# A change to a kernel

A Trainium2 kernel in raw Bass for eight cores. Each change is traced through the code before it is run; then its result is given, and at the end why.

## The inputs

From the reference program:

~~~python
D_MODEL = 2048
BATCH = 8
SEQ = 2048
DEPTH = 1
MEM_LEN = 256
NORM_EPS = 1e-6
MIX_WIDTH = D_MODEL
POOL_WIDTH = MIX_WIDTH // 2
POOL_WINDOWS = (2, 4, 8, 16)
POOL_GROUP = POOL_WIDTH // len(POOL_WINDOWS)
RWKV_WIDTH = MIX_WIDTH - POOL_WIDTH
RWKV_HEAD = 64
RWKV_HEADS = RWKV_WIDTH // RWKV_HEAD
GN_EPS = 64e-5
DECAY_LORA = max(32, int(round(1.8 * RWKV_WIDTH ** 0.5 / 32)) * 32)
AAA_LORA = max(32, int(round(1.8 * RWKV_WIDTH ** 0.5 / 32)) * 32)
GATE_LORA = max(32, int(round(0.6 * RWKV_WIDTH ** 0.8 / 32)) * 32)
SHIFT_COLS = 3 * RWKV_WIDTH + DECAY_LORA + AAA_LORA + GATE_LORA
IN_COLS = POOL_WIDTH + SHIFT_COLS
XATTN_HEADS = 4
XATTN_HEAD_DIM = D_MODEL // XATTN_HEADS
MOE_GROUPS = 4
MOE_EXPERTS_PER_GROUP = 4
MOE_EXPERTS = MOE_GROUPS * MOE_EXPERTS_PER_GROUP
MOE_TOPK = 2
MOE_FF = D_MODEL // 4
kernel_name = "hybrid_pool_rwkv7_memxattn_hmoe"
def setup_inputs(seed: int = 0) -> dict:
    key = jax.random.key(seed)
    ks = iter(jax.random.split(key, 40))
    f32 = jnp.float32
    L, D, C = DEPTH, D_MODEL, RWKV_WIDTH
    def nrm(shape, scale):
        return jax.random.normal(next(ks), shape, f32) * scale
    def gain(shape, base=1.0):
        return base + 0.02 * jax.random.normal(next(ks), shape, f32)
    def unif(shape, lo, hi):
        return jax.random.uniform(next(ks), shape, f32, lo, hi)
    return {
        'x': nrm((BATCH, SEQ, D), 1.0),
        'mem': nrm((BATCH, MEM_LEN, D), 1.0),
        'norm_mix_g': gain((L, D)),
        'w_in': nrm((L, D, IN_COLS), D ** -0.5),
        'pool_w': nrm((L, len(POOL_WINDOWS), POOL_GROUP, POOL_GROUP), POOL_GROUP ** -0.5),
        'pool_scale': gain((L, POOL_WIDTH)),
        'rwkv_mu': unif((L, SHIFT_COLS), 0.0, 1.0),
        'rwkv_w0': unif((L, C), -6.5, -1.5),
        'rwkv_w2': nrm((L, DECAY_LORA, C), 0.5 * DECAY_LORA ** -0.5),
        'rwkv_a0': nrm((L, C), 0.1),
        'rwkv_a2': nrm((L, AAA_LORA, C), AAA_LORA ** -0.5),
        'rwkv_g2': nrm((L, GATE_LORA, C), GATE_LORA ** -0.5),
        'rwkv_k_k': gain((L, C), 0.85),
        'rwkv_k_a': gain((L, C)),
        'rwkv_r_k': nrm((L, RWKV_HEADS, RWKV_HEAD), 0.1),
        'rwkv_ln_w': gain((L, C)),
        'rwkv_ln_b': nrm((L, C), 0.02),
        'w_out': nrm((L, MIX_WIDTH, D), MIX_WIDTH ** -0.5),
        'norm_xattn_g': gain((L, D)),
        'norm_mem_g': gain((L, D)),
        'xattn_w_q': nrm((L, D, D), D ** -0.5),
        'xattn_w_kv': nrm((L, D, 2 * D), D ** -0.5),
        'xattn_w_o': nrm((L, D, D), D ** -0.5),
        'norm_ffn_g': gain((L, D)),
        'moe_w_group': nrm((L, D, MOE_GROUPS), D ** -0.5),
        'moe_b_group': nrm((L, MOE_GROUPS), 0.01),
        'moe_w_expert': nrm((L, D, MOE_EXPERTS), D ** -0.5),
        'moe_b_expert': nrm((L, MOE_EXPERTS), 0.01),
        'moe_w_gate': nrm((L, MOE_EXPERTS, D, MOE_FF), D ** -0.5),
        'moe_w_up': nrm((L, MOE_EXPERTS, D, MOE_FF), D ** -0.5),
        'moe_w_down': nrm((L, MOE_EXPERTS, MOE_FF, D), MOE_FF ** -0.5),
        'norm_final_g': gain((D,)),
    }
~~~

## The kernel

This version passes the check below. Parts that the changes do not touch are left out, as marked.

~~~python
import heapq
import numpy as np
import concourse.bass as bass
import concourse.mybir as mybir
from concourse.bass_utils import run_bass_kernel_spmd
from contextlib import ExitStack
F32 = mybir.dt.float32
BF16 = mybir.dt.bfloat16
I32 = mybir.dt.int32
AF = mybir.ActivationFunctionType
ALU = mybir.AluOpType
AX = mybir.AxisListType
IOA = bass.IndirectOffsetOnAxis
D = 2048
# ... lines 15 to 17 left out
CDEC = float(np.exp(-0.5))
WORDS = 53140
# ... lines 20 to 42 left out
    def next(self):
        b = self.b[self.i % len(self.b)]
        self.i += 1
        return b.fresh()
# ... lines 47 to 51 left out
class Sched:
    ENG = ("pe", "act", "dve", "pool", "sp")
    def __init__(self, nc, es, pre="", nslots=None):
# ... lines 55 to 58 left out
        self.slots = {e: [es.enter_context(nc.semaphore(f"{pre}d_{e}{i}")) for i in range(n)] for e, n in nslots.items()}
        self.ops = []
        self.regions = []
    def op(self, eng, fn, dur, R=(), W=(), P=(), tbl=None, nbytes=0, after=(), bias=0.0, mode=None):
        o = Op()
        o.eng, o.fn, o.dur, o.tbl, o.bytes, o.bias, o.mode = eng, fn, dur, tbl, nbytes, bias, mode
# ... lines 65 to 89 left out
    def mm(self, items, R=(), W=(), P=(), pre=None, **kw):
# ... lines 91 to 121 left out
        for items, R in steps:
# ... lines 123 to 129 left out
    def act(self, out, in_, func, R=(), W=(), P=(), **kw):
        n = fsz(in_)
        dur = (192 + 0.758 * n) if in_.space == "PSUM" else (203 + 0.833 * n)
        for v in kw.values():
            if not isinstance(v, float):
                dur += 60
        return self.op("act", lambda e: e.activation(out=out, in_=in_, func=func, **kw), dur, R, W, P, tbl=TBL.get(func))
    def tt(self, out, a, b, op, R=(), W=(), P=(), eng="dve", after=()):
        n = fsz(out)
        ps = "PSUM" in (a.space, b.space)
        fast = out.dtype == BF16 and a.dtype == BF16 and b.dtype == BF16
        dur = self._dve(n, ps, fast) * (1.6 if eng == "pool" else 1)
        return self.op(eng, lambda e: e.tensor_tensor(out=out, in0=a, in1=b, op=op), dur, R, W, P, after=after)
    def stt(self, out, a, s, b, op0, op1, R=(), W=(), P=(), eng="dve"):
        n = fsz(out)
        dur = self._dve(n, "PSUM" in (a.space, b.space), False) * (1.6 if eng == "pool" else 1)
        return self.op(eng, lambda e: e.scalar_tensor_tensor(out=out, in0=a, scalar=s, in1=b, op0=op0, op1=op1), dur, R, W, P)
# ... lines 147 to 154 left out
    def cp(self, out, a, R=(), W=(), P=(), eng="dve"):
# ... lines 156 to 160 left out
    def red(self, out, a, op, R=(), W=(), P=()):
        return self.op("dve", lambda e: e.tensor_reduce(out=out, in_=a, axis=AX.X, op=op), 60 + 1.23 * fsz(a), R, W, P)
    def memset(self, out, v, W=(), P=(), eng="dve"):
        return self.op(eng, lambda e: e.memset(out, v), 60 + 0.5 * fsz(out), (), W, P)
    def dma(self, eng, out, in_, R=(), W=(), P=(), **kw):
        n = 1
        for s in out.shape:
            n *= s
        nb = n * sum(4 if a.dtype == F32 else 2 for a in (out, in_) if a.space == "DRAM")
        extra = {k: kw.pop(k) for k in list(kw) if k not in ("after", "bias")}
        return self.op(eng, lambda e: e.dma_start(out=out, in_=in_, **extra), 550.0 if eng == "pool" else 60.0, R, W, P, nbytes=nb, **kw)
# ... lines 172 to 178 left out
    def part(self, off, n):
        b = self.alloc(off, n)
        b.a = self.big[:, off:off + n]
        return b
# ... lines 183 to 271 left out
    def emit(self):
# ... lines 273 to 278 left out
        for o in order:
# ... lines 280 to 319 left out
            if not isinstance(r, list):
# ... lines 321 to 324 left out
        self.final = [(self.sem[e], cnt[e]) for e in self.ENG if cnt[e]] + [(s, v) for s, v, _ in slot_n.values()]
        self.ops = []
    def all_sems(self):
        return list(self.sem.values()) + [s for v in self.slots.values() for s in v]
# ... lines 329 to 332 left out
class Al:
    def __init__(self, S, big, start, end):
        self.S, self.big, self.top, self.end = S, big, start, end
    def _b(self, w):
        b = self.S.alloc(self.top, w)
        a = self.big[:, self.top:self.top + w]
        self.top += w
        assert self.top <= self.end, (self.top, self.end)
        return b, a
    def f32(self, n):
        b, a = self._b(n)
        b.a = a
        return b
    def bf16(self, n):
        b, a = self._b((n + 1) // 2)
        b.a = a.bitcast(BF16)[:, 0:n]
        return b
    def f32s(self, k, n):
        return Ring([self.f32(n) for _ in range(k)])
    def bf16s(self, k, n):
        return Ring([self.bf16(n) for _ in range(k)])
def r3(ap, a):
    return ap.rearrange("p (a b) -> p a b", a=a)
# ... lines 356 to 361 stand in the diff
NCST = 932
QT = 512
YB = 2
HS = [slice(0, 64), slice(64, 128)]
def bc(ap, shape, dim):
    return ap.unsqueeze(dim).to_broadcast(shape)
def build(stop=99, fallback=True):
    nc = bass.Bass("TRN2", target_bir_lowering=False)
    def din(name, shape):
        return nc.dram_tensor(name, list(shape), F32, kind="ExternalInput").ap()
    def dint(name, shape, dt=BF16):
        return nc.dram_tensor(name, list(shape), dt, kind="Internal").ap()
    x = din("x", [T, D])
    mem = din("mem", [256, D])
    w_rkv = din("w_rkv", [24, 128, 2048])
    w_pl = din("w_pl", [8, 128, 2048])
    w_lo = din("w_lo", [128, 16 * 288])
# ... lines 379 to 382 left out
    w_out = din("w_out", [D, D])
    w_qT = din("w_qT", [D, D])
    w_kv = din("w_kv", [32, 128, 2048])
    w_o = din("w_o", [D, D])
# ... lines 387 to 389 left out
    wu_l = din("wu_l", [16, 4, 128, 2048])
    wd_l = din("wd_l", [16, 4, 128, 2048])
    gB = din("gB", [4, 128, D])
    gcol = din("gcol", [128, 64])
    pvd = din("pv", [128, NPV])
# ... lines 395 to 401 stand in the diff
    vod = dint("vod", [128, 8, D])
    wec = [dint(n, [16, 4, 128, 2112])[:, :, :, 0:2048] for n in ("wgc", "wuc", "wdc")]
    wel = (wg_l, wu_l, wd_l)
    with ExitStack() as es:
        S = Sched(nc, es)
# ... lines 407 to 413 stand in the diff
        mSI, mL = al.bf16(128), al.bf16(64)
        rmask = al.bf16(QT)
# ... lines 416 to 426 stand in the diff
            S.dma(eng, b.a, cst[:, CST[key]:CST[key] + n], W=[b], **({"allow_slow_non_contiguous": True} if n == 1 else {}))
        ld(identb, "ident", 128, "pool")
        S.dma("sp", pv.a[:, 0:NPV], pvd, P=[pv])
        ld(blk1, "blk1", 128)
        ld(cent, "cent", 64, "pool")
        ld(i64b, "i64", 64, "pool")
        ld(mSI, "mSI", 128, "pool")
        ld(mL, "mL", 64, "pool")
# ... lines 435 to 448 stand in the diff
        pvR.w = pv.p[0]
        S.ts(pvs("nmu", 27), pv.a[:, PV["mu_rkv"]:PV["mu_rkv"] + 27], -1.0, ALU.mult, 1.0, ALU.add, R=[pvR], P=[pv])
        S.ts(pvs("nw0", 16), pv.a[:, PV["w0"]:PV["w0"] + 16], -1.0, ALU.mult, R=[pvR], P=[pv])
        S.ts(pvs("omka", 8), pvs("k_a", 8), -1.0, ALU.mult, 1.0, ALU.add, R=[pvR], P=[pv])
        for nm, v in (("one", 1.0), ("tiny", 1e-24), ("epsg", 64e-5), ("epsn", 1e-6)):
            S.memset(pvs(nm, 1), v, P=[pv])
        def pvc(name, j=0):
            c = PV[name] + j
            return pv.a[:, c:c + 1]
        m = Al(S, big, CONST_W, WORDS)
# ... lines 459 to 465 stand in the diff
        stg = m.bf16s(2, 512)
# ... lines 467 to 473 stand in the diff
        pooled = m.bf16s(3, QT)
        lo1r, sg1r, sg2r = m.bf16s(2, QT), m.bf16s(2, QT), m.bf16s(2, QT)
        lw, lv, g2a, g2b = m.bf16(1024), m.bf16(1024), m.bf16(1024), m.bf16(1024)
        shb, pbb = m.f32(32), m.f32(128)
        shq, pbq = [Buf() for _ in range(27)], [Buf() for _ in range(8)]
# ... lines 479 to 482 left out
        a_ = Al(S, big, WORDS - 3 * D, WORDS)
        first = [a_.f32(D) for _ in range(3)]
# ... lines 485 to 493 left out
        def rstd_from(st):
            S.act(st.a[:, 1:2], st.a[:, 0:1], AF.Ln, R=[st, pv], P=[st], scale=1.0 / D, bias=pvc("epsn"))
            return S.act(st.a[:, 2:3], st.a[:, 1:2], AF.Exp, R=[st], P=[st], scale=-0.5)
        def evac(dst, ps, R, W=(), P=()):
# ... lines 498 to 501 left out
        def transposes(srcs, dst3, R, W=(), P=(), ring=None):
# ... lines 503 to 506 left out
        def norm_tile(src, xt, g0, dst3, dbuf):
            xt.fresh()
            st = sts.next()
            S.dma("sp", xt.a, src, W=[xt])
            S.act(dst3, r3(xt.a, 16), AF.Square, R=[xt], P=[st, dbuf], accum_out=st.a[:, 0:1])
            jk = S.ops[-1]
            rstd_from(st)
            S.act(xt.a, xt.a, AF.Copy, R=[xt, st], W=[xt], scale=st.a[:, 2:3])
            for q in range(4):
                b = pr.next()
                S.mm([(b.a[:, j * 128:(j + 1) * 128], xt.a[:, (q * 4 + j) * 128:(q * 4 + j + 1) * 128], identf.a, True, True, dict(is_transpose=True)) for j in range(4)], R=[xt, identf], W=[b])
                S.tt(dst3[:, q * 4:q * 4 + 4], r3(b.a, 4), bc(gc.a[:, g0 + q * 4:g0 + q * 4 + 4], [128, 4, 128], 2), ALU.mult, R=[b, gc], P=[dbuf], after=[jk])
        hn = {}
        def st_norm(i):
# ... lines 521 to 527 stand in the diff
        S.memset(g2b.a, 0.0, W=[g2b])
        for b_ in sg2r.b:
            S.memset(b_.a, 0.0, W=[b_])
        S.memset(shb.a, 0.0, W=shq)
        S.memset(pbb.a, 0.0, W=pbq)
        S.dma("pool", lw.a[0:64, :], w2, P=[lw])
        S.dma("pool", lv.a[64:128, :], a2, P=[lv])
        S.dma("pool", g2a.a, g2[0:128, :], W=[g2a])
# ... lines 536 to 542 stand in the diff
        GLr = [m.f32s(3, 8) for _ in range(8)]
        Zc, Sc = [m.f32(64) for _ in range(8)], [m.bf16(64) for _ in range(8)]
        bonr = m.f32s(2, QT)
        NBr, KBr = m.bf16s(2, 1024), m.bf16s(2, 1024)
        TVr, TBr, TKr = [m.bf16s(2, QT) for _ in range(3)]
        TTr = m.bf16s(1, QT)
        Wp = m.bf16s(2, 1024)
        Np = m.bf16s(2, QT)
        Zr, Sb = m.f32s(2, 64), m.bf16s(4, 64)
        ysq = m.f32(QT)
        mixr = m.bf16s(3, QT)
        M_TOP = m.top
        def proj(wb, n, tq):
            b = pr.next()
            hnT = r3(hn[tq].a, 16)
# ... lines 558 to 569 stand in the diff
            S.stt(z.a[0:n, :], b.a[0:n, :], nmu, q.a[0:n, 0:QT], ALU.mult, ALU.add, R=[b, q, pv], W=[z])
            S.cp(c, q.a[0:n, QT:QT + 1], R=[q], W=[shq[j]])
        def wload(src):
# ... lines 573 to 579 stand in the diff
            lo1, sg1, sg2 = lo1q[tq], sg1q[tq], sg2q[tq]
# ... lines 581 to 587 stand in the diff
                if bi == 0:
                    S.act(lo1.a[64:128, :], z.a[64:128, :], AF.Copy, R=[z], P=[lo1])
                    S.act(z.a[0:64, :], z.a[0:64, :], AF.Exp, R=[z], W=[z], scale=-2.0)
                    S.act(z.a[0:64, :], z.a[0:64, :], AF.Ln, R=[z, pv], W=[z], bias=pvc("one")[0:64])
                    S.act(z.a[0:64, :], z.a[0:64, :], AF.Exp, R=[z], W=[z], scale=-1.0)
                    S.ts(lo1.a[0:64, :], z.a[0:64, :], 2.0, ALU.mult, -1.0, ALU.add, R=[z], P=[lo1])
                else:
                    dst = (sg1, sg2)[bi - 1]
                    S.act(z.a[0:n, :], z.a[0:n, :], AF.Exp, R=[z], W=[z], scale=-1.0)
                    S.act(z.a[0:n, :], z.a[0:n, :], AF.Ln, R=[z, pv], W=[z], bias=pvc("one")[0:n])
                    S.act(dst.a[0:n, :], z.a[0:n, :], AF.Exp, R=[z], W=[dst], scale=-1.0)
        def pool_piece(k, st_):
            tq, r = k
            gi, cc = divmod(r, 2)
            w = (2, 4, 8, 16)[gi]
            st_ = st_.setdefault(tq, {})
            if cc == 0:
                st_["pw"] = pwr.next()
                S.dma("pool", r3(st_["pw"].a, 2), pool_w[gi].rearrange("(c p) d -> p c d", p=128), W=[st_["pw"]])
            if tq % 2 == 0:
                pws[r] = wload(w_pl[r])
            b = proj(pws[r], 128, tq)
# ... lines 610 to 612 left out
            S.act(p.a[:, 16:16 + QT], b.a, AF.Copy, R=[b], P=[p])
            S.cp(pc, p.a[:, QT:QT + 16], R=[p], W=[pbq[r]])
            src, sh, n = p, 1, 0
            while sh < w:
                dst = (pta, ptb)[n % 2]
                lo = 2 * sh - 1
                S.tt(dst.a[:, lo:16 + QT], src.a[:, lo:16 + QT], src.a[:, lo - sh:16 + QT - sh], ALU.add, R=[src], W=[dst])
                src, sh, n = dst, sh * 2, n + 1
            po = pooled.next()
            S.stt(po.a, src.a[:, 16:16 + QT], 1.0 / w, p.a[:, 16:16 + QT], ALU.mult, ALU.subtract, R=[src, p], W=[po])
            if tq == 0:
                o = (pta, ptb)[n % 2]
                S.tt(o.a[:, 0:16], src.a[:, 16:32], rcnt.a[:, gi * 16:(gi + 1) * 16], ALU.mult, R=[src, rcnt], W=[o])
                S.tt(po.a[:, 0:16], o.a[:, 0:16], p.a[:, 16:32], ALU.subtract, R=[o, p], W=[po])
            st_.setdefault("po", {})[cc] = po
            if cc == 1:
                pw3 = r3(st_["pw"].a, 2)
                for db in range(2):
                    b = pr.next()
                    S.mm([(b.a, pw3[:, c, db * 128:(db + 1) * 128], st_["po"][c].a, c == 0, c == 1) for c in range(2)],
# ... lines 633 to 640 stand in the diff
        units = [dict(hp=h, q=q) for q, h in order]
        uw = {}
        marks = []
        def st_proj(u):
            U = units[u]
            hp, q = U["hp"], U["q"]
            if q % 2 == 0:
                uw[hp] = [wload(w_rkv[t * 8 + hp]) for t in (1, 0, 2)]
            for i, t in enumerate((1, 0, 2)):
                b = proj(uw[hp][i], 128, q)
                z = zr[t].next()
                shifted(b, 128, t, t * 8 + hp, pvc("mu_rkv", t * 8 + hp), pvc("nmu", t * 8 + hp), z)
                U["rkv"[t]] = z
        def st_prep(u):
            U = units[u]
            hp, q = U["hp"], U["q"]
            cs = slice(hp * 128, (hp + 1) * 128)
            k, r, v = U["k"], U["r"], U["v"]
            for t, lx, bias in ((tS, lw, "nw0"), (tA, lv, "na0")):
                b = pr.next()
                S.mm([(b.a, lx.a[:, cs], lo1q[q].a, True, True)], R=[lx, lo1q[q]], W=[b])
                S.act(t.a, b.a, AF.Exp, R=[b, pv], W=[t], scale=-1.0, bias=pvc(bias, hp))
                S.act(t.a, t.a, AF.Ln, R=[t, pv], W=[t], bias=pvc("one"))
                S.act(t.a, t.a, AF.Exp, R=[t], W=[t], scale=-1.0)
            S.op("dve", lambda e: e.tensor_tensor_scan(out=tC.a, data0=rmask.a, data1=tS.a, initial=0.0, op0=ALU.mult, op1=ALU.add), 1260.0,
                 R=[rmask, tS], W=[tC])
            S.act(tQ.a, k.a, AF.Square, R=[k, pv], W=[tQ], scale=pvc("k_k", hp))
            b = pr.next()
# ... lines 669 to 687 stand in the diff
            S.stt(tS.a, r.a, pvc("r_k", hp), tX.a, ALU.mult, ALU.mult, R=[r, tX, pv], W=[tS])
            b = pr.next()
            S.mm([(b.a, blk1.a, tS.a, True, True)], R=[blk1, tS], W=[b])
            bon = bonr.next()
            S.tt(bon.a, b.a, v.a, ALU.mult, R=[b, v], W=[bon])
# ... lines 693 to 695 left out
        def st_solve(u):
            U = units[u]
            AR, BK, vb = U["AR"], U["BK"], U["vb"]
            A3, B3, V3 = r3(AR.a, 8), r3(BK.a, 8), r3(vb.a, 8)
            NB, KB = NBr.next(), KBr.next()
# ... lines 701 to 703 left out
            S.mm(quad(lambda h, c: Q8[HS[h], c, :], lambda h, c: A3[HS[h], c, 0:64], lambda h, c: B3[HS[h], c, 0:64], 64), R=[AR, BK], W=[s1])
            S.tt(r3(N0.a, 8), Q8, bc(mL.a, [128, 8, 64], 1), ALU.mult, R=[s1, mL], W=[N0])
            S.mm(quad(lambda h, c: P8[HS[h], c, :], lambda h, c: B3[HS[h], c, 0:64], lambda h, c: A3[HS[h], c, :], 128), R=[AR, BK], W=[pair])
            S.tt(r3(NB.a, 8), P8, mb, ALU.mult, R=[pair, mSI], W=[NB])
            S.mm(quad(lambda h, c: P8[HS[h], c, :], lambda h, c: B3[HS[h], c, 64:128], lambda h, c: A3[HS[h], c, :], 128), R=[AR, BK], W=[pair])
            S.tt(r3(KB.a, 8), P8, mb, ALU.mult, R=[pair, mSI], W=[KB])
            tr = []
            for ring, src, idm in ((TVr, lambda h, c: V3[HS[h], c, :], cent), (TBr, lambda h, c: B3[HS[h], c, 0:64], i64b), (TKr, lambda h, c: B3[HS[h], c, 64:128], i64b)):
                t = ring.next()
                S.mm(quad(lambda h, c: Q8[HS[h], c, :], src, lambda h, c: idm.a[HS[h], :], 64), R=[BK, vb, idm], W=[s1])
# ... lines 714 to 755 left out
        def st_chain(u):
            U = units[u]
            A3, N3, K3, V3, B3, C3 = [r3(U[n].a, 8) for n in ("AR", "NB", "KB", "TV", "TB", "TK")]
            AR, NB, KB, TV, TB, TK, GL = [U[n] for n in ("AR", "NB", "KB", "TV", "TB", "TK", "GL")]
            Y3 = r3(bky.a, 8)
            bky.fresh()
            hp, chain = U["hp"], chains[U["hp"]]
            ys_ = []
            for c in range(8):
# ... lines 765 to 769 left out
                if Sp is not None:
                    it += [(cza[HS[h], :], A3[HS[h], c, 0:64], Sp.a[HS[h], :], False, True) for h in range(2)]
                S.mm(it, R=[KB, TV, TB, TK, AR] + ([Sp] if Sp else []), P=[bkc])
                Z = Zr.next() if c < 7 else Zc[hp].fresh()
                if Sp is None:
                    S.cp(Z.a, cza, R=[bkc], W=[Z])
                else:
                    S.stt(Z.a, chain["Z"].a, chain["G"][0], cza, ALU.mult, ALU.add, R=[chain["Z"], chain["G"][1], bkc], W=[Z])
                ys_.append((c, Sp))
                if c % YB == YB - 1:
                    it = []
                    for c_, Sq in ys_:
                        g = []
                        for h in range(2):
                            y = Y3[HS[h], c_, :]
                            if Sq is not None:
                                g.append((y, Sq.a[HS[h], :], A3[HS[h], c_, 64:128], True, False))
# ... lines 787 to 789 left out
                    S.mm(it, R=[AR, NB, KB, TV] + [Sq for _, Sq in ys_ if Sq], P=[bky])
                    ys_ = []
                marks.append(S.ops[-1])
                Sn = Sb.next() if c < 7 else Sc[hp].fresh()
                S.act(Sn.a, Z.a, AF.Copy, R=[Z, GL], W=[Sn], scale=GL.a[:, c:c + 1])
                chain.update(S=Sn, Z=Z, G=(GL.a[:, c:c + 1], GL))
        def st_y(u):
            U = units[u]
            hp, q = U["hp"], U["q"]
            cs = slice(hp * 128, (hp + 1) * 128)
# ... lines 800 to 802 left out
            S.act(ysq.a, b.a, AF.Ln, R=[b, pv], W=[ysq], scale=1.0 / 64, bias=pvc("epsg"))
            S.act(ysq.a, ysq.a, AF.Exp, R=[ysq], W=[ysq], scale=-0.5)
            S.tt(ysq.a, bky.a, ysq.a, ALU.mult, R=[bky, ysq], W=[ysq])
            S.stt(ysq.a, ysq.a, pvc("ln_w", hp), U["bon"].a, ALU.mult, ALU.add, R=[ysq, U["bon"], pv], W=[ysq])
            b = pr.next()
            S.mm([(b.a, g2a.a[:, cs], sg1q[q].a, True, False), (b.a, g2b.a[:, cs], sg2q[q].a, False, True)],
# ... lines 809 to 815 stand in the diff
        ejobs = [(wec[k][e][c], wel[k][e][c], wed[k][e][c]) for e in range(16) for c in range(4) for k in range(3)]
        ejobs = [j for n, j in enumerate(ejobs) if (n + 1) * ERC // 48 > n * ERC // 48]
        qkq, voq = [Buf() for _ in range(4)], [Buf() for _ in range(4)]
        mT3 = r3(memT.a, 16)
        def cpiece(src):
            w = cw.next()
            S.dma("pool", w.a, src, W=[w])
            return w
        def spill(b, dst, dq, gain=None):
            s_ = stg.next()
            if gain is None:
                evac(s_.a, b.a, R=[b], W=[s_])
            else:
                S.tt(r3(s_.a, 2), r3(b.a, 2), bc(gain, [128, 2, 256], 2), ALU.mult, R=[b, gc], W=[s_])
# ... lines 830 to 836 stand in the diff
                for t in range(2):
                    KV = KVr.next()
                    kv.append(KV)
                    for jp in range(2):
                        b = pr.next()
                        steps = []
                        for i in range(2):
                            for g in range(4):
                                w = cpiece(w_kv[t * 16 + h * 4 + jp * 2 + i][:, g * 512:(g + 1) * 512])
                                w3 = r3(w.a, 4)
                                steps.append(([(b.a[:, i * 256:(i + 1) * 256], w3[:, k, :], mT3[:, g * 4 + k, :], g + k == 0, g * 4 + k == 15) for k in range(4)], [w, memT]))
# ... lines 848 to 851 left out
                for c4 in range(4):
                    ws = [cpiece(w_qT[(h * 4 + i) * 128:(h * 4 + i + 1) * 128, c4 * 512:(c4 + 1) * 512]) for i in range(4)]
                    for cp_ in range(0, 4, 2):
                        b = pr.next()
                        for c in (cp_, cp_ + 1):
                            o_ = b.a[:, (c - cp_) * 256:(c - cp_ + 1) * 256]
                            S.mm([(o_, ws[i].a[:, c * 128:(c + 1) * 128], K3[:, i, :], i == 0, i == 3) for i in range(4)], R=ws + [kv[0]], P=[b])
# ... lines 859 to 861 left out
                for db in range(4):
                    ws = [cpiece(w_o[(h * 4 + i) * 128:(h * 4 + i + 1) * 128, db * 512:(db + 1) * 512]) for i in range(4)]
                    for mc in range(2):
                        b = pr.next()
                        S.mm([(b.a, V3[:, i, mc * 128:(mc + 1) * 128], ws[i].a, i == 0, i == 3) for i in range(4)], R=ws + [kv[1]], W=[b])
                        spill(b, vod[:, h * 2 + mc, db * 512:(db + 1) * 512], voq[h])
                        yield mc == 0
        if stop >= 2:
# ... lines 870 to 875 stand in the diff
                    st_proj(u)
                if 2 <= u:
                    st_chain(u - 2)
                    st_y(u - 2)
                if 1 <= u <= 32:
                    st_solve(u - 1)
                if u < 32:
# ... lines 883 to 886 left out
                    if u in (0, 15, 17):
                        while held:
                            held = next(cg, None)
                            done += 1
                        st_lora({0: 1, 15: 2, 17: 3}[u])
                    if u == 0:
                        for f_ in first:
                            s_, e_, _ = next(r for r in S.regions if r[2] is f_)
                            for s0, e0, o_ in S.regions:
                                if s0 < e_ and s_ < e0 and o_ is not f_:
# ... lines 897 to 919 stand in the diff
                S.alias(b_, subs)
            hT = d_.bf16(D)
            E32, Eb, ET = d_.f32(1024), d_.bf16(1024), d_.bf16(1024)
            h2T = d_.f32(16 * 128)
# ... lines 924 to 929 stand in the diff
            LG = d_.f32s(2, 4 * 20)
            rsd = d_.f32s(2, 4)
            rt = d_.f32(608)
            Fi, Fr = d_.f32(4 * 48), d_.f32(4 * 72)
            ohr = d_.f32(512)
            selb = d_.bf16(4 * 24)
            w_r3 = w_r.rearrange("p (k n) -> p k n", k=16)
            S.memset(wrg.a, 0.0, W=[wrg])
            S.dma("sp", wrg3[:, :, 0:20], w_r3, R=[wrg], W=[wrg])
            S.tt(wrg3[:, :, 0:20], wrg3[:, :, 0:20], bc(gc.a[:, 16:32], [128, 16, 20], 2), ALU.mult, R=[wrg, gc], W=[wrg])
            S.dma("sp", brt.a, b_r.to_broadcast([128, 20]), W=[brt])
            S.memset(run.a, 0.0, W=[run])
            dps = Ring(bank)
            for b_ in bank[0:3] + bank[6:8]:
                b_.r += pair.users()
            S.memset(tab.a, 0.0, W=[tab])
            S.memset(tabi.a, 0.0, W=[tabi])
            h2d = [Buf() for _ in range(16)]
            gatd = Buf()
            rv = {}
            def routing(bt, lgb, rsb):
# ... lines 951 to 1020 left out
                for j in range(4):
                    o_ = b.a[:, j * 24:(j + 1) * 24]
                    S.mm([(o_, LTb.a, sb3[:, j, :], True, j == 0)] + [(o_, onesb.a, sb3[:, i, :], False, i == j - 1) for i in range(j)],
                         R=[LTb, onesb, selb], P=[b])
                S.mm([(b.a[:, 96:120], onesb.a, sb3[:, i, :], i == 0, i == 3) for i in range(4)], R=[onesb, selb], P=[b])
                S.tt(pw_, r3(b.a[:, 0:96], 4), bc(run.a, [128, 4, 24], 1), ALU.add, [b, run], [rnk])
                S.tt(run.a, b.a[:, 96:120], run.a, ALU.add, [b, run], [run])
                S.tt(A(tmp), pw_, sel3, ALU.mult, [rnk, sel], [tmp])
                S.red(rk.a, A(tmp), ALU.add, [tmp], [rk])
                S.tt(r3(ohr.a[:, 0:512], 4), bc(iota.a, [128, 4, 128], 1), b3(rk.a, 128), ALU.is_equal, [iota, rk], [ohr])
                S.ts(tok.a, i20.a[:, 0:4], float(bt * 512), ALU.add, iop.a[:, 0:1], ALU.add, R=[i20, iop], W=[tok])
# ... lines 1032 to 1036 left out
                for dst, f_, n in ((tabi, Fi, 48), (tab, Fr, 72)):
# ... lines 1038 to 1041 left out
            def recast(o):
                nj[0] += 1
                while (nj[1] - len(ejobs)) * 120 < nj[0] * nj[1] and ejobs:
                    d_, s_, bs = ejobs.pop(0)
                    S.dma("pool", d_, s_, P=[bs], after=[o])
            tl = {}
            def d_load(tt):
                hb, hq = hbs[tt % 4]
# ... lines 1050 to 1057 stand in the diff
                hb, hq, mxb, st = tl[tt]
                m3 = r3(mxb.a, 16)
                for db in dbs:
                    b = dps.next()
                    ds_ = slice(db * 512, (db + 1) * 512)
                    S.group([([(b.a, m3[:, kc, :], wo3[kc][:, ds_], kc == 0, kc == 15) for kc in range(8 * g, 8 * g + 8)], [mxb] + wok[8 * g:8 * g + 8])
                             for g in range(2)], b)
                    S.tt(hb[:, ds_], b.a, hb[:, ds_], ALU.add, R=[b, hq[db]], W=[hq[db]])
# ... lines 1066 to 1072 left out
            def d_norm(tt):
                hb, hq, mxb, st = tl[tt]
                S.act(mxb.a, hb, AF.Square, R=hq, W=[mxb], P=[st], accum_out=st.a[:, 0:1])
                rstd_from(st)
                tposes(hb, hq, r3(hT.a, 16), hT.fresh())
            def d_scores(tt):
# ... lines 1079 to 1081 left out
                for half in range(2):
                    b = dps.next()
                    S.mm([(b.a, hT3[:, kc, :], QK4[half][:, :, kc, :], kc == 0, kc == 15) for kc in range(16)], R=[hT] + QKh[half * 2:half * 2 + 2], W=[b])
                    for i in range(2):
                        h = half * 2 + i
                        S.act(E32.a[:, h * 256:(h + 1) * 256], b.a[:, i * 256:(i + 1) * 256], AF.Exp, R=[b, st], P=[E32, st], scale=st.a[:, 2:3],
# ... lines 1088 to 1091 left out
            def d_mem(tt):
                hb, hq, mxb, st = tl[tt]
                ET3 = r3(ET.a, 8)
                transposes([Eb.a[:, k * 128:(k + 1) * 128] for k in range(8)], ET3, [Eb], P=[ET.fresh()], ring=dps)
                for db in range(4):
# ... lines 1097 to 1102 left out
            def d_route(tt):
                hb, hq, mxb, st = tl[tt]
# ... lines 1105 to 1146 left out
        if stop >= 5:
# ... lines 1148 to 1151 left out
            ti = tabi.a.rearrange("p (b f) -> p b f", b=24)
            tb = tab.a.rearrange("p (b f) -> p b f", b=24)
            S.ts(idf.a, ti[:, :, 1], -1e6, ALU.mult, 1e6, ALU.add, R=[tabi], W=[idf])
            S.tt(idf.a, idf.a, ti[:, :, 0], ALU.add, R=[idf, tabi], W=[idf])
            S.cp(idx.a, idf.a, R=[idf], W=[idx])
            S.red(flg.a, run.a, ALU.max, R=[run], W=[flg])
            S.ts(flg.a, flg.a, 128.0, ALU.is_gt, R=[flg], W=[flg])
            S.cp(flgi.a, flg.a, R=[flg], W=[flgi])
            r6 = r3(run.a, 4)
            n4 = r3(nmx.a, 4)
            S.red(n4[:, :, 0], r6[:, :, 0:3], ALU.max, R=[run], P=[nmx])
            for i, (a, b, c) in ((1, (0, 3, 4)), (2, (1, 3, 5)), (3, (2, 4, 5))):
                S.tt(n4[:, :, i], r6[:, :, a], r6[:, :, b], ALU.max, R=[run], P=[nmx])
                S.tt(n4[:, :, i], n4[:, :, i], r6[:, :, c], ALU.max, R=[run, nmx], P=[nmx])
            S.ts(nmi.a, nmx.a, 128.0, ALU.min, 1.0, ALU.max, R=[nmx], W=[nmi])
            shp = Buf()
            def shapes(e):
                regs = [es.enter_context(e.register(f"nm{i}")) for i in range(16)]
                one, w128, three = [es.enter_context(e.register(n)) for n in ("c1", "c128", "c3")]
                e.load(regs, nmi.a[0:1, :])
                for rg, v in ((one, 1), (w128, 128), (three, 3)):
                    e.reg_mov(rg, v)
                for i in range(0, 16, 4):
                    e.move_shape([e.shape_register(j) for j in range(i, i + 4)], [[(one, regs[j]), (w128, three), (one, one), (one, one)] for j in range(i, i + 4)])
            wxr = Ring([S.part(o_, 1024) for o_ in WP[:12]])
            for b_ in wxr.b:
# ... lines 1178 to 1184 stand in the diff
            hidr = e_.bf16s(2, 4 * 384)
            sbr = e_.bf16s(2, 384)
            ys = [(e_.f32(D), [Buf() for _ in range(4)]) for _ in range(8)]
            for b_, subs in ys:
                S.alias(b_, subs)
            S.dma("sp", gF.a, gB[3], W=[gF])
            S.dma("sp", gL.a, gB[2], W=[gL])
            eps_, gps_ = Ring(bank[0:6]), Ring(bank[6:8])
            outd = [Buf() for _ in range(24)]
            bk, XE = {}, {}
            yfree = list(range(8))
# ... lines 1196 to 1202 left out
            def gather_ops(b):
                g, i = divmod(b, 6)
# ... lines 1205 to 1208 left out
                S.op("pool", lambda e: e.indirect_dma_start(out=y.a, out_offset=None, in_=h2_s, in_offset=IOA(ap=idx.a[:, b:b + 1], axis=0),
                                                            bounds_check=BCV, oob_is_err=False), 1000.0, R=[idx] + h2d, W=yq, nbytes=1 << 20)
                for q in range(4):
                    c = slice(q * 512, (q + 1) * 512)
                    S.stt(xn.a[:, c], y.a[:, c], tb[:, b, 2:3], gF.a[:, c], ALU.mult, ALU.mult, R=[yq[q], tab, gF], W=[xnq[q]])
# ... lines 1214 to 1246 left out
            for e in range(16):
# ... lines 1248 to 1254 left out
                for ffc in range(4):
                    pg, pu = eps_.next(), eps_.next()
                    for k, pp in ((0, pg), (1, pu)):
                        w = piece(k, e, ffc)
                        w3 = r3(w.a, 16)
# ... lines 1260 to 1265 left out
                ws = {}
                for db, j in [(db, j) for db in range(4) for j in range(3)] if e < 15 else [(db, j) for j in range(3) for db in range(4)]:
# ... lines 1268 to 1270 left out
                    w3 = r3(w.a, 4)
                    ds_ = slice(db * 512, (db + 1) * 512)
                    y, yq, _ = bk[b]
# ... lines 1274 to 1286 left out
        if stop >= 5 and fallback:
            fv = nc.values_load(flgi.a[0:1, 0:1], min_val=0, max_val=1, skip_runtime_bounds_check_because="a comparison gives 0 or 1")
            with nc.If(fv > 0):
                with nc.Fori(0, NTT) as it:
# ... lines 1291 to 1309 left out
                    for e in range(16):
                        ws = []
# ... lines 1312 to 1345 left out
def host_consts(inp):
# ... lines 1347 to 1352 left out
    for k, src, n in (("pool_scale", "pool_scale", 8), ("w0", "rwkv_w0", 8), ("a0", "rwkv_a0", 8), ("k_k", "rwkv_k_k", 8), ("k_a", "rwkv_k_a", 8),
                      ("ln_w", "rwkv_ln_w", 8), ("ln_b", "rwkv_ln_b", 8), ("r_k", "rwkv_r_k", 8)):
        pvh[:, PV[k]:PV[k] + n] = col(np.asarray(inp[src][0]).reshape(-1), n)
# ... lines 1356 to 1359 left out
    cst = np.zeros((128, NCST), f)
    p = np.arange(128)
    s = p % 64
    t64 = np.arange(64)
    cst[:, 0:128] = np.eye(128, dtype=f)
# ... lines 1365 to 1370 left out
    tt = np.arange(16)
    for gi, w in enumerate((2, 4, 8, 16)):
        cst[:, 576 + gi * 16:592 + gi * 16] = (1.0 / np.minimum(tt + 1, w)).astype(f)[None, :]
# ... lines 1374 to 1376 left out
    cst[:, 900:904] = 128.0 * np.arange(4)
    for c in range(20):
        cst[c::32, 912 + c] = 1.0
    rm = np.ones((128, QT), f)
    rm[:, ::64] = 0.0
    w_r = np.concatenate([inp["moe_w_group"][0], inp["moe_w_expert"][0]], 1).astype(f)
    b_r = np.concatenate([inp["moe_b_group"][0], inp["moe_b_expert"][0]])[None, :].astype(f)
    gcol = np.concatenate([col(inp[n][0], 16) for n in ("norm_xattn_g", "norm_ffn_g", "norm_mix_g", "norm_mem_g")], 1)
    return dict(gB=gBh, pv=pvh, cst=cst, rmask=rm, gcol=gcol, w_r=w_r.reshape(16, 128, 20).transpose(1, 0, 2).reshape(128, 320), b_r=b_r)
def make_in_maps(inp, cores):
    c = host_consts(inp)
    f = np.float32
    w_in = np.asarray(inp["w_in"][0], f)
    def blocks(w):
# ... lines 1391 to 1397 stand in the diff
        wu_l=np.asarray(inp["moe_w_up"][0], f).reshape(16, 16, 128, 4, 128).transpose(0, 3, 2, 1, 4).reshape(16, 4, 128, 2048),
        wd_l=np.asarray(inp["moe_w_down"][0], f).reshape(16, 4, 128, 4, 512).transpose(0, 3, 2, 1, 4).reshape(16, 4, 128, 2048), **c)
    shared = {k: np.ascontiguousarray(np.asarray(v, f)) for k, v in shared.items()}
    maps = []
    for b in cores:
        mp = dict(shared)
        mp["x"] = np.ascontiguousarray(inp["x"][b])
        mp["mem"] = np.ascontiguousarray(inp["mem"][b])
        maps.append(mp)
    return maps
def kernel(**inputs):
    inp = {k: np.asarray(v) for k, v in inputs.items()}
    nc = build()
    maps = make_in_maps(inp, list(range(8)))
    res = run_bass_kernel_spmd(nc, maps, core_ids=list(range(8)))
    return np.stack([np.asarray(r["out"]) for r in res.results], 0).astype(np.float32)
~~~

## The check

Each version is built for the chip and then run in the instruction-level simulator with its race detector on. The run must end, and the outputs must be finite and agree with the reference within bounds. A version can fail by a data race, a semaphore race, a deadlock, NaN or inf, wrong values, a read of memory that it has not written, or a refusal by the build. The simulator fills memory that was never written with NaN and refuses most reads of bytes that still belong to an earlier tile.

## Change 1, to the kernel above

~~~diff
--- before.py
+++ after.py
@@ -356,6 +356,7 @@
 PV = dict(pool_scale=0, mu_rkv=8, mu_lo=32, w0=35, a0=43, k_k=51, k_a=59, ln_w=67, ln_b=75, r_k=83, nmu=91, nw0=118, na0=126, omka=134, one=142, tiny=143, epsg=144, epsn=145, cneg=146)
 EXM, ERC = 18, 36
 GBIAS = -30000.0
+CR = (3.04, 3.04, 13, 19, 3.04)
 NPV = 91
 NPVT = 148
 CST = dict(ident=0, blk1=128, mSI=256, mL=384, i64=448, cent=512, rcnt=576, LT=640, iota=768, iop=896, i20=900, sm4=912)
@@ -395,7 +396,7 @@
     cst = din("cst", [128, NCST])
     rmask_d = din("rmask", [128, QT])
     out = nc.dram_tensor("out", [T, D], F32, kind="ExternalOutput").ap()
-    mixd = dint("mixd", [4, 128, 16, QT])
+    mixd = dint("mixd", [16, 128, 16, 128])
     h2_s = dint("h2_s", [T, D], F32)
     gat_s = dint("gat_s", [T, 16], F32)
     qkd = dint("qkd", [128, 4, 16, 256])
@@ -407,7 +408,7 @@
         big = S.big = es.enter_context(nc.sbuf_tensor("big", [128, WORDS], F32))[:]
         psum = es.enter_context(nc.psum_tensor("ps", [128, 4096], F32))[:]
         bank = [Buf(psum[:, i * 512:(i + 1) * 512]) for i in range(8)]
-        CONST_W = 1544
+        CONST_W = 1207
         al = Al(S, big, 0, CONST_W)
         identf, blk1 = al.f32(128), al.f32(128)
         identb, i64b, cent = al.bf16(128), al.bf16(64), al.bf16(64)
@@ -416,11 +417,7 @@
         rcnt = al.f32(64)
         pv = al.f32(NPVT)
         gc = al.f32(64)
-        LTb, onesb = al.bf16(128), al.bf16(128)
-        iota, iop, i20, sm4 = al.f32(128), al.f32(1), al.f32(4), al.f32(20)
-        run, tab, tabi, idf, idx, flg, flgi = al.f32(24), al.f32(72), al.f32(48), al.f32(24), al.f32(24), al.f32(1), al.f32(1)
-        nmx, nmi = al.f32(16), al.f32(16)
-        nmi.a = nmi.a.bitcast(I32)
+        run, tab, tabi, idx, flg, flgi = al.f32(24), al.f32(72), al.f32(48), al.f32(24), al.f32(1), al.f32(1)
         idx.a, flgi.a = idx.a.bitcast(I32), flgi.a.bitcast(I32)
         sst2 = al.f32s(3, 8)
         def ld(b, key, n, eng="sp"):
@@ -435,14 +432,8 @@
         S.dma("pool", rmask.a, rmask_d, W=[rmask])
         ld(rcnt, "rcnt", 64)
         ld(identf, "ident", 128)
-        ld(LTb, "LT", 128, "pool")
-        ld(iota, "iota", 128)
-        ld(iop, "iop", 1)
-        ld(i20, "i20", 4)
-        ld(sm4, "sm4", 20)
         S.dma("sp", gc.a, gcol, W=[gc])
         S.ts(gc.a[:, 0:16], gc.a[:, 0:16], float(512 ** -0.5), ALU.mult, R=[gc], W=[gc])
-        S.memset(onesb.a, 1.0, W=[onesb])
         def pvs(name, n):
             return pv.a[:, PV[name]:PV[name] + n]
         pvR = Buf()
@@ -459,7 +450,7 @@
         HN_OFF = m.top
         hnr = m.bf16s(2, 16 * QT)
         AC_OFF = m.top
-        xt1 = m.f32(D)
+        xts = [m.f32(D) for _ in range(2)]
         memT = m.bf16(16 * 256)
         KVr = m.bf16s(2, 4 * 256)
         cw = m.bf16s(8, 512)
@@ -467,7 +458,7 @@
         WR_OFF = m.top
         wring = m.bf16s(8, 2048)
         pwr = m.bf16s(2, 512)
-        qsh = [m.f32(513) for _ in range(3)]
+        qsh = m.f32s(2, 513)
         zr = [m.f32s(2, QT) for _ in range(3)]
         pb_ = m.f32(16 + QT)
         pta, ptb = m.f32(16 + QT), m.f32(16 + QT)
@@ -521,7 +512,7 @@
             q = i // 4
             if i % 4 == 0:
                 hn[q] = hnr.next()
-            xt = first[i % 4] if i < 8 and i % 4 < 3 else xt1
+            xt = first[i % 4] if i < 8 and i % 4 < 3 else xts[i % 2]
             norm_tile(x[i * 128:(i + 1) * 128, :], xt, 32, r3(hn[q].a, 16)[:, :, (i % 4) * 128:(i % 4 + 1) * 128], hn[q])
         S.memset(lw.a[64:128, :], 0.0, P=[lw])
         S.memset(lv.a[0:64, :], 0.0, P=[lv])
@@ -536,7 +527,7 @@
         S.dma("pool", g2b.a[0:32, :], g2[128:160, :], R=[g2b], W=[g2b])
         for i in range(4):
             st_norm(i)
-        tS, tA, tC, tP, tN, tK, tX, tQ = [m.f32(QT) if i != 4 else m.f32(8 * 65) for i in range(8)]
+        tS, tA, tC, tN, tX, tQ = [m.f32(QT) if i != 3 else m.f32(8 * 65) for i in range(6)]
         ARr = m.bf16s(3, 1024)
         BKr = m.bf16s(2, 1024)
         vbr = m.bf16s(2, QT)
@@ -558,12 +549,12 @@
             steps = []
             for g in range(4):
                 w, o_ = (wb[g], 0) if isinstance(wb, list) else (wb, 4 * g)
-                w3 = r3(w.a, 4 if isinstance(wb, list) else 16)
+                w3 = r3(w.a[:, 0:4 * n], 4) if isinstance(wb, list) else r3(w.a, 16)
                 steps.append(([(b.a[0:n, :], w3[:, o_ + k, 0:n], hnT[:, 4 * g + k, :], g + k == 0, 4 * g + k == 15) for k in range(4)], [w, hn[tq]]))
             S.group(steps, b)
             return b
         def shifted(b, n, typ, j, mu, nmu, z):
-            q = qsh[typ]
+            q = qsh.next()
             c = shb.a[0:n, j:j + 1]
             S.cp(q.a[0:n, 0:1], c, R=[shq[j]], W=[q])
             S.act(q.a[0:n, 1:QT + 1], b.a[0:n, :], AF.Copy, R=[b, pv], P=[q], scale=mu)
@@ -573,7 +564,6 @@
             w = wring.next()
             S.dma("pool", w.a, src, W=[w])
             return w
-        wl3 = w_lo.rearrange("p (k n) -> p k n", k=16)
         lo1q, sg1q, sg2q = {}, {}, {}
         def st_lora(tq):
             lo1q[tq], sg1q[tq], sg2q[tq] = lo1r.next(), sg1r.next(), sg2r.b[tq % 2]
@@ -581,7 +571,7 @@
             for bi, (c0, n) in enumerate(((0, 128), (128, 128), (256, 32))):
                 ws = [cw.next() for _ in range(4)]
                 for g in range(4):
-                    S.dma("pool", r3(ws[g].a, 4)[:, :, 0:n], wl3[:, 4 * g:4 * g + 4, c0:c0 + n], W=[ws[g]])
+                    S.dma("pool", ws[g].a[:, 0:4 * n], w_lo[:, 16 * c0 + 4 * g * n:16 * c0 + 4 * (g + 1) * n], W=[ws[g]])
                 b = proj(ws, n, tq)
                 z = zr[bi].next()
                 shifted(b, n, bi, 24 + bi, pv.a[0:n, PV["mu_lo"] + bi:PV["mu_lo"] + bi + 1], pv.a[0:n, PV["nmu"] + 24 + bi:PV["nmu"] + 25 + bi], z)
@@ -633,8 +623,10 @@
                          R=[st_["pw"], st_["po"][0], st_["po"][1]], W=[b])
                     mx = mixr.next()
                     S.act(mx.a, b.a, AF.Copy, R=[b, pv], W=[mx], scale=pvc("pool_scale", gi * 2 + db))
-                    S.dma("sp", mixd[tq][:, gi * 2 + db, :], mx.a, R=[mx], P=[mixq[tq]])
+                    S.dma("sp", mixs(tq, gi * 2 + db), r3(mx.a, 4), R=[mx], P=[mixq[tq]])
         mixq = [Buf() for _ in range(4)]
+        def mixs(q, j):
+            return mixd[4 * q:4 * q + 4, :, j, :].rearrange("t p c -> p t c")
         pst, pws = {}, {}
         order = [(q, h) for h in range(6) for q in (0, 1)] + [(0, 6), (0, 7), (1, 6), (1, 7), (2, 0), (2, 1), (3, 0), (3, 1)]
         order += [(q, h) for h in range(2, 6) for q in (2, 3)] + [(2, 6), (2, 7), (3, 6), (3, 7)]
@@ -669,19 +661,19 @@
             S.mm([(b.a, blk1.a, tQ.a, True, True)], R=[blk1, tQ], W=[b])
             S.act(tQ.a, b.a, AF.Ln, R=[b, pv], W=[tQ], bias=pvc("tiny"))
             S.act(tQ.a, tQ.a, AF.Exp, R=[tQ], W=[tQ], scale=-0.5)
-            S.stt(tK.a, k.a, pvc("k_k", hp), tQ.a, ALU.mult, ALU.mult, R=[k, tQ, pv], W=[tK])
+            S.stt(tQ.a, k.a, pvc("k_k", hp), tQ.a, ALU.mult, ALU.mult, R=[k, tQ, pv], W=[tQ])
             S.act(tX.a, tA.a, AF.Identity, R=[tA, pv], W=[tX], scale=pvc("k_a", hp), bias=pvc("omka", hp))
-            S.act(tP.a, tC.a, AF.Exp, R=[tC], W=[tP], scale=CDEC)
             n3 = r3(tN.a, 8)
             S.act(n3[:, :, 1:65], r3(tC.a, 8), AF.Exp, R=[tC], P=[tN], scale=-CDEC)
+            S.act(tC.a, tC.a, AF.Exp, R=[tC], W=[tC], scale=CDEC)
             S.tt(tX.a, tX.a, k.a, ALU.mult, R=[tX, k], W=[tX])
-            S.tt(tA.a, tA.a, tK.a, ALU.mult, R=[tA, tK], W=[tA])
+            S.tt(tA.a, tA.a, tQ.a, ALU.mult, R=[tA, tQ], W=[tA])
             AR, BK, vb, GL = ARr.next(), BKr.next(), vbr.next(), GLr[hp].next()
             U.update(AR=AR, BK=BK, vb=vb, GL=GL)
             A3, B3 = r3(AR.a, 8), r3(BK.a, 8)
-            S.stt(A3[:, :, 0:64], r3(tK.a, 8), -1.0, n3[:, :, 0:64], ALU.mult, ALU.mult, R=[tK, tN], P=[AR])
-            S.tt(B3[:, :, 0:64], r3(tA.a, 8), r3(tP.a, 8), ALU.mult, R=[tA, tP], P=[BK])
-            S.tt(B3[:, :, 64:128], r3(tX.a, 8), r3(tP.a, 8), ALU.mult, R=[tX, tP], P=[BK])
+            S.stt(A3[:, :, 0:64], r3(tQ.a, 8), -1.0, n3[:, :, 0:64], ALU.mult, ALU.mult, R=[tQ, tN], P=[AR])
+            S.tt(B3[:, :, 0:64], r3(tA.a, 8), r3(tC.a, 8), ALU.mult, R=[tA, tC], P=[BK])
+            S.tt(B3[:, :, 64:128], r3(tX.a, 8), r3(tC.a, 8), ALU.mult, R=[tX, tC], P=[BK])
             S.tt(A3[:, :, 64:128], r3(r.a, 8), n3[:, :, 1:65], ALU.mult, R=[r, tN], P=[AR])
             S.cp(GL.a, n3[:, :, 64], R=[tN], W=[GL])
             S.act(vb.a, v.a, AF.Copy, R=[v], W=[vb])
@@ -809,7 +801,7 @@
                  R=[g2a, g2b, sg1q[q], sg2q[q]], W=[b])
             mx = mixr.next()
             S.stt(mx.a, ysq.a, pvc("ln_b", hp), b.a, ALU.add, ALU.mult, R=[ysq, b, pv], W=[mx])
-            S.dma("sp", mixd[q][:, 8 + hp, :], mx.a, R=[mx], P=[mixq[q]])
+            S.dma("sp", mixs(q, 8 + hp), r3(mx.a, 4), R=[mx], P=[mixq[q]])
         n3 = r3(tN.a, 8)
         S.memset(n3[:, :, 0:1], 1.0, P=[tN])
         wed = [[[Buf() for _ in range(4)] for _ in range(16)] for _ in range(3)]
@@ -830,7 +822,7 @@
             S.dma("sp", dst, s_.a if gain is None else r3(s_.a, 2), R=[s_], P=[dq])
         def c_steps():
             for i in range(2):
-                norm_tile(mem[i * 128:(i + 1) * 128, :], xt1, 48, mT3[:, :, i * 128:(i + 1) * 128], memT)
+                norm_tile(mem[i * 128:(i + 1) * 128, :], xts[i], 48, mT3[:, :, i * 128:(i + 1) * 128], memT)
                 yield
             for h in range(4):
                 kv = []
@@ -870,6 +862,8 @@
             st_lora(0)
             cg = c_steps()
             NS = 82
+            rate = [CR[0] if u < CR[2] else CR[1] if u < CR[3] else CR[4] for u in range(34)]
+            cgoal = [sum(rate[1:u + 1]) for u in range(34)]
             done, held = 0, False
             for u in range(32 + 2):
                 if u < 32:
@@ -897,23 +891,23 @@
                                     assert o_.w is None and not o_.p
                                     o_.r += f_.users()
                     if stop >= 3:
-                        while done < NS and done * 27 < NS * u:
+                        while done < NS and done < cgoal[u]:
                             held = next(cg, None)
                             done += 1
         for ji, (d_, s_, bs) in enumerate(ejobs[:EXM * 4]):
             S.dma("pool", d_, s_, P=[bs], after=[marks[ji * 232 // (EXM * 4)]])
         ejobs = ejobs[EXM * 4:]
         if stop >= 4:
-            WP = [HN_OFF + i * 1024 for i in range(4)] + [AC_OFF + i * 1024 for i in range(7)] + [WR_OFF + i * 1024 for i in range(5)]
+            WP = [HN_OFF + i * 1024 for i in range(4)] + [AC_OFF + i * 1024 for i in range(9)] + [WR_OFF + i * 1024 for i in range(3)]
             wok = [S.part(o_, 1024) for o_ in WP]
             wo3 = [b_.a.bitcast(BF16) for b_ in wok]
-            QKh = [S.part(o_, 2048) for o_ in (HN_OFF + 4096, HN_OFF + 6144, WR_OFF + 5120, WR_OFF + 7168)]
-            QK4 = [big[:, o_:o_ + 4096].bitcast(BF16).rearrange("p (h c m) -> p h c m", h=2, c=16) for o_ in (HN_OFF + 4096, WR_OFF + 5120)]
-            VOh = [S.part(WR_OFF + 9216 + 2048 * h, 2048) for h in range(4)]
-            VO3 = r3(big[:, WR_OFF + 9216:WR_OFF + 17408].bitcast(BF16), 8)
+            QKh = [S.part(o_, 2048) for o_ in (HN_OFF + 4096, HN_OFF + 6144, WR_OFF + 3072, WR_OFF + 5120)]
+            QK4 = [big[:, o_:o_ + 4096].bitcast(BF16).rearrange("p (h c m) -> p h c m", h=2, c=16) for o_ in (HN_OFF + 4096, WR_OFF + 3072)]
+            VOh = [S.part(WR_OFF + 7168 + 2048 * h, 2048) for h in range(4)]
+            VO3 = r3(big[:, WR_OFF + 7168:WR_OFF + 15360].bitcast(BF16), 8)
             for i in range(16):
                 S.dma("pool", wo3[i], w_out[i * 128:(i + 1) * 128, :], W=[wok[i]])
-            d_ = Al(S, big, WR_OFF + 17408, WORDS)
+            d_ = Al(S, big, WR_OFF + 15360, WORDS)
             mxr = d_.bf16s(2, 16 * 128)
             hbs = [(d_.f32(D), [Buf() for _ in range(4)]) for _ in range(4)]
             for b_, subs in hbs:
@@ -924,6 +918,17 @@
             wrg = d_.f32(16 * 32)
             wrg3 = r3(wrg.a, 16)
             brt = d_.f32(20)
+            iota = d_.f32(128)
+            LTb, onesb = d_.bf16(128), d_.bf16(128)
+            iop, i20, sm4 = d_.f32(1), d_.f32(4), d_.f32(20)
+            nmx, nmi, idf = d_.f32(16), d_.f32(16), d_.f32(24)
+            nmi.a = nmi.a.bitcast(I32)
+            ld(iota, "iota", 128)
+            ld(LTb, "LT", 128, "pool")
+            ld(iop, "iop", 1)
+            ld(i20, "i20", 4)
+            ld(sm4, "sm4", 20)
+            S.memset(onesb.a, 1.0, W=[onesb])
             L4 = d_.f32(128)
             gbr = d_.f32s(2, 64)
             sst = d_.f32s(4, 16)
@@ -1050,8 +1055,7 @@
                 for b_ in hq:
                     b_.fresh()
                 mxb, st = mxr.next(), sst.next()
-                q_, o_ = divmod(tt * 128, QT)
-                S.dma("sp", r3(mxb.a, 16), mixd[q_][:, :, o_:o_ + 128], R=[mixq[q_]], W=[mxb])
+                S.dma("sp", mxb.a, mixd[tt].rearrange("p k c -> p (k c)"), R=[mixq[tt // 4]], W=[mxb])
                 S.dma("sp", hb.a, x[tt * 128:(tt + 1) * 128, :], W=hq)
                 tl[tt] = (hb.a, hq, mxb, st)
             def d_out(tt, dbs):
@@ -1178,7 +1182,7 @@
                 b_.a = b_.a.bitcast(BF16)
             g_ = Al(S, big, HN_OFF + 4096, AC_OFF)
             gL, gF = g_.f32(D), g_.f32(D)
-            e_ = Al(S, big, WR_OFF + 1024, WORDS)
+            e_ = Al(S, big, AC_OFF + 8192, WORDS)
             XEr = Ring([e_.bf16(16 * 384) for _ in range(5)])
             xn, xnq = e_.bf16(D), [Buf() for _ in range(4)]
             S.alias(xn, xnq)
@@ -1391,7 +1395,7 @@
         n = w.shape[1] // 128
         return w.reshape(16, 128, n, 128).transpose(2, 1, 0, 3).reshape(n, 128, 2048)
     shared = dict(
-        w_pl=blocks(w_in[:, 0:1024]), w_rkv=blocks(w_in[:, 1024:4096]), w_lo=w_in[:, 4096:4384].reshape(16, 128, 288).transpose(1, 0, 2).reshape(128, 16 * 288),
+        w_pl=blocks(w_in[:, 0:1024]), w_rkv=blocks(w_in[:, 1024:4096]), w_lo=np.concatenate([w_in[:, a:a + n].reshape(16, 128, n).transpose(1, 0, 2).reshape(128, 16 * n) for a, n in ((4096, 128), (4224, 128), (4352, 32))], 1),
         pool_w=inp["pool_w"][0], w2=inp["rwkv_w2"][0], a2=inp["rwkv_a2"][0], g2=inp["rwkv_g2"][0],
         w_out=inp["w_out"][0], w_qT=np.asarray(inp["xattn_w_q"][0]).T, w_kv=blocks(np.asarray(inp["xattn_w_kv"][0], f)), w_o=inp["xattn_w_o"][0],
         wg_l=np.asarray(inp["moe_w_gate"][0], f).reshape(16, 16, 128, 4, 128).transpose(0, 3, 2, 1, 4).reshape(16, 4, 128, 2048),
~~~

### Trace

1. The hunks in order.
 - `CR` constants are added.
 - `mixd` goes from [4,128,16,512] to [16,128,16,128].
 - `CONST_W` goes from 1544 to 1207. LTb, onesb, iota, iop, i20, sm4, nmx, nmi and idf leave the constants, with their loads and one memset.
 - `xt1` becomes `xts` (two), and `qsh` becomes a ring of two.
 - `tP` and `tK` go. `tC` and `tQ` are rewritten in place.
 - `proj`, `st_lora` and the host `w_lo` use packed columns.
 - Mix stores go through `mixs`, and `d_load` reads `mixd[tt]`.
 - The c_steps pace comes from `cgoal`.
 - `WP`, `QKh`, `VOh`, `d_` and `e_` get new offsets.
 - The nine removed buffers reappear in `d_`.

2. Constant space in words: 256 (identf, blk1), 128 (identb, i64b, cent), 96 (mSI, mL), 256 (rmask), 64 (rcnt), 148 (pv), 64 (gc), 170 (run to flgi) and 24 (sst2). The sum is 1206, within 1207. The removed buffers total 128+153+24+32 = 337 = 1544-1207, so this closes.

3. Space of `m`. HN_OFF = 1207 and AC_OFF = 9399. `xts` ends at 13495, memT at 15543, KVr at 16567, cw at 18615 and stg at 19127 = WR_OFF. wring to zr end at 31929, and the lora and pool buffers end at 38025. The six temporaries take 3080, to 41105, and the rest through mixr reaches 53073. WORDS is 53140, leaving 67 words (268 bytes). The old sum was 52899. Lines 479 to 482 are left out and may allocate; whether they take more than 67 words cannot be formed.

4. `first` lies at 46996 to 53140. The assertion at u = 0 needs its overlapped buffers unused. tN is below 41172 even with all 67 spare words counted, and bonr ends by 46228. NBr and later buffers are first used in solve, chain and later stages. The new offsets do not put an early-written temporary under `first`.

5. In place `tC`: `S.act(n3..., r3(tC.a, 8), ... R=[tC], P=[tN], scale=-CDEC)` is recorded before `S.act(tC.a, tC.a, AF.Exp, R=[tC], W=[tC], scale=CDEC)`. The write follows the read by dependence. Both B3 products then read exp(+CDEC·C), the former tP. `tQ` becomes k·k_k·rsqrt elementwise, and tA and A3 read it under R=[..tQ]. tN is index 3, so `i != 3` gives it 520 words. This closes.

6. `shifted`: trips one and two take slots 0 and 1, and trip three returns to slot 0. Is its last reader covered? Both the stt and the carry cp list R with q, and `next` calls `fresh()` as zr does. The copy into column 0 (W) and the activation into 1:513 (P) do not overlap. This closes.

7. `w_lo`: blocks start at 16·0, 16·128 = 2048 and 16·256 = 4096, with widths 2048, 2048 and 512, total 4608. For c0 = 256, g = 3 the slice is 4480:4608, the last four k chunks of 32 columns. `r3(w.a[:, 0:4*n], 4)` gives [128,4,32]. The host comprehension writes k-major blocks in the same order. This closes.

8. `mixd`: q = 3, j = 15 writes rows 12 to 15 as [128,4,128] from `r3(mx.a, 4)`. `d_load(15)` reads `mixd[15]`, 2048 contiguous bf16 per partition, ordered (k c), and m3 splits by 16. `R=[mixq[tt // 4]]` names the four-row group. This closes.

9. Pace: every rate is 3.04. cgoal[1] is 3.04, giving four steps where the old test also gave four. cgoal[27] is 82.08, so done reaches 82. The generator yields 2 + 4·(4+8+8) = 82 times, so all its code up to the last yield is recorded. `xts` readers are recorded before `wok` is made.

10. Phase D layout: four WP pieces in HN, nine from 9399 to 18615, three from 19127 to 22199. QKh follows to 26295 and VOh to 34487, where `d_` starts. `d_` gains 337 words of room and 337 words of buffers, so the fit is unchanged. The loads of iota, LTb, iop, i20 and sm4 precede the routing calls, and onesb is memset.

11. Where does nmi now lie? From 34487: mxr to 36535, hbs to 44727, hT to 45751, E32, Eb and ET to 47799, h2T to 49847, wrg to 50359, brt to 50379, iota to 50507, LTb and onesb to 50635, iop, i20 and sm4 to 50660, nmx to 50676, nmi to 50692, idf to 50716.

12. Phase E layout: wxr uses WP[:12], ending at AC_OFF+8192 = 17591, where `e_` begins. XEr ends at 32951, xn at 33975, hidr at 35511, sbr at 35895. ys[0] to ys[7] run to 52279. ys[7] is 50231 to 52279 and covers nmi. Before the change nmi was a constant, and no phase E buffer covered it.

13. Is every use of nmi recorded before ys[7] is made? Its write `S.ts(nmi.a, ...)` is. Its read is `e.load(regs, nmi.a[0:1, :])` inside `def shapes(e)`. The printed lines from that def through `wxr`, `g_`, `e_` and `ys` run without a gap and hold no `S.op` with `shapes`. The op is therefore recorded after `ys` exists.

14. Does the allocator still order a ys[7] write after that late read? Its body is left out. The printed u = 0 block adds `o_.r += f_.users()` by hand for buffers used after an overlapping allocation, which indicates that users are taken over when the allocation is made. On that reading ys[7] inherits the DVE write of nmi but not the later register load.

15. The writer is the indirect DMA with `R=[idx] + h2d, W=yq`. None of these names the shape load or `shp`. If the load is on another engine, such as PE, only an incidental wait could order it. The Trainium skill's architecture page says engines have separate instruction streams ordered only through semaphores. The choice from `yfree` and the engine of the shape op are left out. Weight-ring waits may also cover a late gather, so the fault is likely rather than certain.

16. idf, nmx and the routing constants have their printed uses before `e_`; idx, tab, run and flgi stay constant. The only newly exposed late access found is nmi. The forecast is an unordered register load of nmi against the gather into ys[7]. The unseen 67-word margin ranks second. A pass would need the shape op to share the Pool queue, or a PE wait to precede that gather.

Verdict before the run: it fails with a data race (chance of passing: 44 in 100).

### Result

The version failed with a data race.

~~~text
RaceCondition: Single-core race (core 0)
WRITE(big) without proper synchronization with prior op READ(big) which is PE_sequencer instruction #21896, but this WRITE is only synchronized with PE_sequencer instructions through #21894. The current op is SDMA packets on SWDGE queue 0 (qPoolDynamic) engines 0,1,2,3,4,5,6,7,8,9,10,11,12,13,14,15 (#565 on engine 0).
Prior Instruction I-27239 :  PE TensorLoad out=[R[PE_nm0], R[PE_nm1], R[PE_nm2], R[PE_nm3], R[PE_nm4], R[PE_nm5], R[PE_nm6], R[PE_nm7], R[PE_nm8], R[PE_nm9], R[PE_nm10], R[PE_nm11], R[PE_nm12], R[PE_nm13], R[PE_nm14], R[PE_nm15]] in=[dt.int32@big_set+50676:[[53140, 1], [1, 16]]] 
Current Instruction I-27234 :  PL DMACopy wait:S[d_sp7]>=192 out=[dt.float32@big_set+50231:[[53140, 128], [1, 2048]]] in=[dt.float32@h2_s_set:[[2048, 2048], [1, 2048]], dt.int32@big_set+1163:[[53140, 128], [1, 1]], R[Pool_Pool_bc_snap_44]] queue=qPoolDynamic mode=Copy oob_is_err=False cce_op=AluOpType.bypass single_packet=False ant_dge_precooked=False  update:S[d_pool5]+=16
~~~

## Trying a fix

Steps 11 to 15 found this. The prior PE TensorLoad reads nmi at 50676 to 50692; the current Pool DMACopy writes ys[7] from 50231, ending at 52279. Moving nmi into `d_` exposed it. Allocated after selb, it lies at 52836, clear of every ys.

~~~diff
--- before.py
+++ after.py
@@ -922,6 +922,5 @@
             LTb, onesb = d_.bf16(128), d_.bf16(128)
             iop, i20, sm4 = d_.f32(1), d_.f32(4), d_.f32(20)
-            nmx, nmi, idf = d_.f32(16), d_.f32(16), d_.f32(24)
-            nmi.a = nmi.a.bitcast(I32)
+            nmx, idf = d_.f32(16), d_.f32(24)
             ld(iota, "iota", 128)
             ld(LTb, "LT", 128, "pool")
@@ -939,4 +938,6 @@
             ohr = d_.f32(512)
             selb = d_.bf16(4 * 24)
+            nmi = d_.f32(16)
+            nmi.a = nmi.a.bitcast(I32)
             w_r3 = w_r.rearrange("p (k n) -> p k n", k=16)
             S.memset(wrg.a, 0.0, W=[wrg])
~~~

nmi now occupies 52836 to 52852, 557 words above the end of ys[7], so no gather into ys can write it. The `d_` total is unchanged. Before the change `e_` reached 53128 after ys, so left-out lines can add at most 12 words there. The other moved buffers have their printed uses before `e_`. What remains is a second race in the left-out phase E lines or in the fallback, hidden so far; a pass is likely. Chance of passing: 84 in 100.

The patched version passed the check.

The pass confirms that moving `nmi` removes the reported overlap; the patched version was not run on a chip. This cures the fault by separate storage and adds no wait. The 337 words taken out of the constants stay out, and the printed total of `d_` is unchanged. The placement holds only while phase E ends below `nmi`: the ceiling of 12 further words in `e_` follows from its printed layout before the change and the assertion in `Al`, and any other allocation in the left-out lines is not seen.

## Why change 1 failed

Words shared by two lifetimes are safe only if the later writer is ordered after the last reader of the earlier one, register loads included. The need for that order comes from the message and the Trainium skill's architecture overview: engines are ordered only through semaphores. Before the change, placement among the constants protected `nmi`. A chip could be harmed: if gathered rows land first, PE loads float bits as shape counts (not run).

The trace in hindsight. The forecast of failure was right. Steps 11 to 13 decided it: the recounts of `nmi` and `ys[7]` agree with the message, and the shape op is not among the printed lines before `ys`. Step 14 inferred from the u = 0 block how the allocator takes over users; its body stays unseen, and the runs fit that reading. Step 15 offered PE only as an example and left `yfree` and the weight-ring waits open. The message settles that the load is on PE and that no wait orders the gather for b = 7 after it. Step 9's count of 82 yields rests partly on left-out lines. Step 3's doubt is settled: the patched version leaves that space as it was and passes, so the unseen lines take at most 67 words.

To carry over. When a change moves a buffer from permanent space into an arena that a later allocator overlays, find its readers, register loads included, and check that each is recorded before the overlaying buffers are allocated, where the allocator takes over users at that point, or that their writers are ordered after it. Otherwise give the buffer words that the later allocator does not reach.
